# Two-layer encoder with windowed, grouped and memory attention and convolutional feed-forward

A Trainium2 kernel in Tile, and a series of changes to it. Each change is traced through the code, then its result is given.

The kernel runs two encoder layers over 512 tokens of 1024 features, which stay on chip transposed in `xT`. Engine calls are first recorded on a `Tape`, which derives their dependencies and plans an order; `play` then issues them, and the framework supplies semaphores and slots. In the products with weights each fp32 operand is split into a high and a low F32R part, and nearly every such product is three matmuls that accumulate in PSUM. In the feed-forward part the first `N_PLAIN` blocks are computed directly and the others by `up(n)`, with seven half-size products, the last of which, together with `up_finish`, runs inside the next `up`, if there is one. The gated results `acts` 0 to 15 lie mostly in the eight slots of the `ring` tiles and are read in groups of four by four `down_grouped` calls each; the last six go to `down` or `down_last`.

## The inputs

The reference program's inputs, by name, type and shape:

~~~text
x: float32 [1, 512, 1024]
mem: float32 [1, 256, 1024]
norm_mix: float32 [2, 1024]
w_in: float32 [2, 1024, 2304]
na_rpb: float32 [2, 8, 15, 31]
gqa_q_norm: float32 [2, 64]
gqa_k_norm: float32 [2, 64]
w_out: float32 [2, 1024, 1024]
norm_mem_q: float32 [2, 1024]
norm_mem_kv: float32 [2, 1024]
w_mem_q: float32 [2, 1024, 512]
w_mem_kv: float32 [2, 1024, 1024]
w_mem_o: float32 [2, 512, 1024]
norm_ffn: float32 [2, 1024]
w_up: float32 [2, 1024, 5632]
conv_w: float32 [2, 3, 5632]
conv_b: float32 [2, 5632]
w_down: float32 [2, 2816, 1024]
norm_final: float32 [1024]
~~~

## The kernel

This version passes the check below. Parts that the changes do not touch are left out, as marked.

~~~python
import re
from contextlib import ExitStack
import numpy as np
import concourse.bass as bass
import concourse.tile as tile
from concourse import mybir
from concourse.masks import make_identity
from concourse._compat import with_exitstack
F32 = mybir.dt.float32
F32R = mybir.dt.float32r
AF = mybir.ActivationFunctionType
ALU = mybir.AluOpType
AX = mybir.AxisListType
PSUM = bass.MemoryType.PSUM
DRAM = bass.MemoryType.DRAM
P = 128
S = 512
D = 1024
DEPTH = 2
GW = 64
ROWS = 8
NB = S // P
KC = D // P
HD = 64
MEMN = 256
MB = MEMN // P
D_FF = 2816
NF = D_FF // P
N_GROUPED = 16
N_PLAIN = 6
N_COLS = 256
BEHIND = 5
EPS = 1e-6
BIG = 3.0e38
MASKED = -1.0e30
HALVES = [slice(S // 2, S), slice(0, S // 2)]
FIRST = [HALVES[0], (0, 0, 1), (1, 0, 1), (2, 0, 1), HALVES[1], 1, (0, 1, 1), (1, 1, 1), (2, 1, 1), 2]
for k in range(2, KC, 2):
    FIRST += [*[(u, k, 2) for u in range(3)], *range(k + 1, min(k + 3, KC))]
WIN = [0, 64, 192, 256]
WTYPE = [0, 1, 1, 2]
NA_ORDER = [("q", 0), ("k", 0), ("q", 1), ("k", 1), ("v", 0), ("q", 2), ("k", 2), ("q", 3), ("k", 3)]
G_MIX, G_MQ, G_MKV, G_FFN, CW, CB = 0, 8, 16, 24, 32, 32 + 6 * NF
NPAR = CB + 2 * NF
NA_FILL = 2050
GQA_FILL = [1850] * 16 + [3450, 2900, 2400, 2400]
MEM_FILL = [1, 1, 2, 2, 1, 3, 1, 3, 1, 3, 1]
N_ROWS = 3
LATE = 3600
N_RAW, N_W, AHEAD, AHEAD_HELD, N_WARM, N_LATE, N_FIRST = 3, 4, 2, 5, 7, 4, (12, 22)
def behind(n):
    return [] if n < N_PLAIN else range(0 if n == N_PLAIN else n - BEHIND, min(n - BEHIND + 1, N_GROUPED))
ENGINES = range(5)
E_PE, E_ACT, E_DVE, E_POOL, E_SP = ENGINES
HANDOVER, LANDING, IN_FLIGHT, GRACE = 40.0, 1800.0, 8, 140.0
IN_PSUM = ("mm", "sc", "tr")
TWO_INPUTS = ("tensor_add", "tensor_sub", "tensor_mul", "tensor_tensor", "scalar_tensor_tensor")
FAST = ("tensor_scalar", "tensor_copy")
ASIDE = {"mm": 1, "r": 9, "t": 9, "s": 9}
PLANS = [((60.0, 300.0, 300.0, 300.0, 0.0), 300, margin, ASIDE, 3) for margin in (40.0, 80.0, 120.0)]
def columns(ap):
    n = 1
    for _, c in ap.ap[1:]:
        n *= c
    return n
def run(ap):
    n = 1
    for step, c in reversed(ap.ap[1:]):
        if step != n:
            break
        n *= c
    return n
def tag_of(tensor):
    return re.sub(r"(_\d+)+$", "", tensor.name)
class Step:
    __slots__ = ("i", "engine", "name", "call", "reads", "writes", "busy", "length", "moved", "shared", "needs", "frees",
                 "after", "leads", "opens", "tiles")
    def __init__(self, i, engine, name, call, args, kwargs):
        self.i, self.engine, self.name, self.call = i, engine, name, (call, args, kwargs)
        self.reads, self.writes = [], []
        for n, a in [*enumerate(args), *kwargs.items()]:
            if hasattr(a, "tensor") or type(a).__name__ == "Tile":
                a = a if hasattr(a, "ap") and not callable(a.ap) else a[:]
                (self.writes if n in (0, "out", "accum_out") else self.reads).append(a)
        self.needs, self.frees, self.after, self.leads = set(), set(), set(), set()
        self.opens, self.tiles, self.moved = [], [], 0
        if name == "dma_start":
            self.busy = self.length = 450.0
            to, source = self.writes[0], self.reads[0] if self.reads else None
            runs = min(run(a) for a in (to, source) if a is not None)
            inside = source is not None and type(source.tensor).__name__ == type(to.tensor).__name__ == "Tile"
            rate = 205.0 if to.shape[0] < P or inside else 285.0 if runs < 256 else 340.0 if runs < 512 else 375.0
            self.moved = 4 / rate
            for c in to.shape:
# ... lines 95 to 99 left out
        ends = self.reads[:: max(1, len(self.reads) - 1)] if name in TWO_INPUTS else self.reads[:1] + self.writes
        self.shared = engine == E_POOL and columns(self.writes[0]) > 8 or (
            engine == E_DVE and (name in TWO_INPUTS or name in FAST and (name == "tensor_copy" or columns(self.writes[0]) > 4))
            and all(tag_of(a.tensor) not in IN_PSUM for a in ends))
    def times(self):
        n = max(columns(a) for a in (self.writes if self.engine == E_PE else self.reads + self.writes))
        if self.engine == E_PE:
# ... lines 107 to 109 left out
            return busy, busy + 170.0
        narrow = min(a.ap[0][1] for a in self.writes) < P
        if self.engine == E_ACT:
            busy = 68.0 + 0.805 * n if any(tag_of(a.tensor) in IN_PSUM for a in self.reads) else 85.0 + 0.855 * n
# ... lines 114 to 130 left out
class Taped:
    def __init__(self, tape, engine, calls):
        self.tape, self.engine, self.calls, self.ns = tape, engine, calls, 0.0
    def __getattr__(self, name):
        return lambda *a, **k: self.tape.take(self.engine, name, getattr(self.calls, name), a, k)
    def matmul(self, out, lhsT, rhs, **k):
        n = 1
        for d in rhs.shape[1:]:
            n *= d
        self.ns += max(107.0, (n + 32) / 2.4)
        self.tape.take(self.engine, "matmul", self.calls.matmul, (out, lhsT, rhs), k)
class Tape:
    def __init__(self):
        self.steps, self.tag, self.users, self.opened = [], {}, {}, {}
        self.written, self.read, self.in_order = {}, {}, None
    def take(self, engine, name, call, args, kwargs):
# ... lines 147 to 155 left out
        for x in s.needs:
            self.steps[x].frees.add(s.i)
        for x in s.after:
            self.steps[x].leads.add(s.i)
        self.steps.append(s)
    def touch(self, s, a, writes):
# ... lines 162 to 171 left out
        if t.name not in s.tiles:
            s.tiles.append(t.name)
            self.users[t.name].append(s.i)
            s.after.add(self.users[t.name][0])
        last, readers = self.written[t.name], self.read[t.name]
        part = np.zeros(last.shape, bool)
        if self.tag[t.name] in IN_PSUM:
            part[:] = writes = True
        else:
            at = np.array([a.offset % row])
            for step, c in a.ap[1:]:
                at = (at[:, None] + (np.arange(c) * step)[None, :]).ravel()
            p = a.offset // row
            part[p // 32 : (p + a.ap[0][1] - 1) // 32 + 1, at] = True
        s.needs.update(int(x) for x in np.unique(last[part]) if x >= 0)
        if not writes:
# ... lines 188 to 190 left out
        for x in list(readers):
            if x != s.i and (readers[x] & part).any():
                s.needs.add(x)
                readers[x] = readers[x] & ~part
                if not readers[x].any():
                    del readers[x]
        last[part] = s.i
    def due(self, start, rank):
        later = [[] for _ in self.steps]
        for tag, tiles in self.opened.items():
            tiles = sorted(tiles, key=lambda t: rank[self.users[t][0]])
            for a, b in zip(tiles, tiles[self.bufs.get(tag, len(tiles)) :]):
                first = self.users[b][0]
                for x in self.users[a]:
                    if rank[x] < rank[first]:
                        later[x].append(first)
        at, now = [0.0] * len(self.steps), 0.0
        by_rank = sorted(self.steps, key=lambda s: rank[s.i])
        for s in by_rank:
            if s.engine == E_PE:
                now = start[s.i]
            at[s.i] = now + 30000.0 * (s.engine != E_PE)
        for s in reversed(by_rank):
            long = HANDOVER + (s.busy + LANDING + s.moved if s.moved else s.length)
            for x in s.frees:
                same = self.steps[x].engine == s.engine and not s.moved
                at[s.i] = min(at[s.i], at[x] - (s.busy if same and s.engine == E_PE else long))
            for x in s.leads:
                at[s.i] = min(at[s.i], at[x])
            for x in later[s.i]:
                at[s.i] = min(at[s.i], at[x] - long)
        return at
    def run(self, due, rank, patience, ahead, margin=0.0, aside={}, order=None, rng=None):
        steps = self.steps
        todo = [len(s.needs) + len(s.after) for s in steps]
        start, ready, free = [-1.0] * len(steps), [0.0] * len(steps), [0.0] * 5
        taken, open_to = [], [[] for _ in ENGINES]
        program = [[] for _ in ENGINES]
        for i in order or sorted(range(len(steps)), key=lambda i: rank[i]):
            program[steps[i].engine].append(i)
        head = [0] * 5
        slow = [1.0] * len(steps) if rng is None else [1.0 + 0.04 * rng.random() * (s.engine != E_PE) for s in steps]
        late = [margin] * len(steps) if rng is None else [80.0 * rng.random() for _ in steps]
        for s in steps:
            if not todo[s.i]:
                open_to[s.engine].append(s.i)
        slots = {tag: [0.0] * self.bufs.get(tag, len(o)) for tag, o in self.opened.items()}
        left = {t: len(u) for t, u in self.users.items()}
        waiting = {tag: sorted(o, key=lambda t: rank[self.users[t][0]]) for tag, o in self.opened.items()}
        ends = {}
        pool = vector = memory = 0.0
        flying = [0.0] * IN_FLIGHT
        def room(s):
            t = 0.0
            for x in s.opens:
                tag = self.tag[x]
                n = len(slots[tag])
                if not n or not order and x != waiting[tag][0] and (n <= aside.get(tag, n) or x not in waiting[tag][:5]):
                    return None
                t = max(t, min(slots[tag]))
            return t
        for _ in steps:
            best = None
            for e in ENGINES:
                if order or e == E_PE:
                    while head[e] < len(program[e]) and start[program[e][head[e]]] >= 0:
                        head[e] += 1
# ... lines 258 to 342 left out
    def play(self, tc):
# ... lines 344 to 347 left out
        for i in self.plan():
            call, args, kwargs = self.steps[i].call
            call(*args, **kwargs)
            while n < len(issued):
                if type(issued[n]).__name__ != "BassTilePoolBoundary":
                    if issued[n].engine in last:
                        tc.add_manual_dep(issued[n], last[issued[n].engine], follows, reason="planned")
# ... lines 355 to 357 left out
    def __init__(self, parts, first):
        self.parts, self.first = parts, first
    def __getitem__(self, i):
        return self.parts[self.first + i]
class Late:
    def __init__(self, pe):
        self.pe, self.todo = pe, []
    def __call__(self, n, fn):
        self.todo.append((self.pe.ns + n * LATE, fn))
    def tick(self):
        now = [e for e in self.todo if e[0] <= self.pe.ns]
        self.todo = [e for e in self.todo if e[0] > self.pe.ns]
        for _, fn in now:
            fn()
    def force(self):
        self.todo.sort(key=lambda e: e[0])
        if self.todo:
            self.todo.pop(0)[1]()
    def flush(self):
        while self.todo:
            self.force()
class Filler:
    def __init__(self, pe, late, *gens):
        self.pe, self.late, self.gens, self.owed, self.gate = pe, late, list(gens), 0.0, None
    def closed(self):
        return not self.gens or self.gate is not None and not self.gate()
    def step(self, n):
        while n > 0 and not self.closed():
            try:
                self.gate = next(self.gens[0])
                n -= 1
                self.late.tick()
            except StopIteration:
                self.gens.pop(0)
    def run(self, ns):
        self.owed += ns
        self.late.tick()
        while self.owed > 0 and not self.closed():
            t = self.pe.ns
            self.step(1)
            self.owed -= self.pe.ns - t
    def finish(self):
        while self.gens:
            while self.closed():
                assert self.late.todo
                self.late.force()
            self.step(1 << 30)
        self.late.flush()
# ... lines 406 to 415 left out
def encoder_kernel(ctx: ExitStack, tc: tile.TileContext, t: dict, out: list):
    nc = tc.nc
    tape = Tape()
    PE, ACT, DVE, POOL, SP = (
        Taped(tape, e, calls) for e, calls in zip(ENGINES, (nc.tensor, nc.scalar, nc.vector, nc.gpsimd, nc.sync)))
    late = Late(PE)
    LO_A, SUMS, LO_S = DVE, POOL, DVE
    cpool = ctx.enter_context(tc.tile_pool(name="cpool", bufs=1))
    xpool = ctx.enter_context(tc.tile_pool(name="xpool", bufs=1))
    wpool = ctx.enter_context(tc.tile_pool(name="wpool", bufs=N_W))
    rpool = ctx.enter_context(tc.tile_pool(name="rpool", bufs=23))
    tpool = ctx.enter_context(tc.tile_pool(name="tpool", bufs=14))
    spool = ctx.enter_context(tc.tile_pool(name="spool", bufs=24))
    psum = ctx.enter_context(tc.tile_pool(name="psum", bufs=2, space=PSUM))
    uid = [0]
    def nm(s):
        uid[0] += 1
        return f"{s}_{uid[0]}"
    def rtile(shape, dt=F32R):
        return rpool.tile([P, *shape], dt, tag="r", name=nm("r"), padded_shape=[P, *pad(shape)])
    def pad(shape):
        n = 1
        for s in shape[1:]:
            n *= s
        return [1024 // n, *shape[1:]]
    def rpair():
        hl = rtile((2, S))
        return hl[:, 0, :], hl[:, 1, :]
    def tmp(shape=(S,)):
        return tpool.tile([P, *shape], F32, tag="t", name=nm("t"))
    def small(n):
        return spool.tile([P, n], F32, tag="s", name=nm("s"), padded_shape=[P, 16])
    def ps(tag, bufs):
        return psum.tile([P, S], F32, tag=tag, name=nm(tag), bufs=bufs)
# ... lines 450 to 455 left out
    def raw_tile():
# ... lines 457 to 459 left out
        else:
            raw = wpool.tile([P, nk, ncol], F32, tag="raw", name=nm("raw"), bufs=N_RAW)
        raws.append(raw)
        return raw, src
    def emit_raw():
        SP.dma_start(*raw_tile())
    def operand_of(v, tile, sub):
        w = tile.rearrange("p (n k) c -> p n k c", n=2)
        ACT.copy(w[:, 0], v)
        sub.tensor_sub(w[:, 1], v, f(w[:, 0]))
        return [(w[:, 0, k], w[:, 1, k]) for k in range(4)]
    def wtile(tag):
        return wpool.tile([P, KC, P], F32R, tag=tag, name=nm(tag))
# ... lines 473 to 484 left out
    def emit_split(act=ACT, cuts=2):
# ... lines 486 to 500 left out
        else:
            hi = wpool.tile([P, nk, ncol], F32R, tag="hi", name=nm("hi"))
            lo = wpool.tile([P, nk, ncol], F32R, tag="lo", name=nm("lo"))
# ... lines 504 to 525 left out
    def stored(*shape):
        nonlocal at
        n = P * int(np.prod(shape))
        at += n
        v = t["w"][at - n : at]
        return v.rearrange("(p k c) -> p k c", p=P, c=shape[1]) if shape[1:] else v.rearrange("(p c) -> p c", p=P)
# ... lines 532 to 535 left out
    def get_wide(name):
        return [get_w((name, kq), min(AHEAD, 3 - kq)) for kq in range(4)]
    def mm3(ps, ah, al, bh, bl, start, stop):
        PE.matmul(ps, ah, bh, start=start, stop=False)
        PE.matmul(ps, ah, bl, start=False, stop=False)
        PE.matmul(ps, al, bh, start=False, stop=stop)
    def gemm_T(ps, w, ops, ks, first, last, c=slice(0, P)):
        wh, wl = w
        for k in ks:
            mm3(ps, wh[:, k, c], wl[:, k, c], *ops[k], k == first, k == last)
    xpair = [xpool.tile([P, 2, S + 1], F32, tag=f"x{c}", name=f"xT{c}") for c in range(KC // 2)]
    xg0 = [xpair[c // 2][:, c % 2] for c in range(KC)]
    xT = [x[:, 0:S] for x in xg0]
    par = cpool.tile([P, DEPTH, NPAR], F32, name="par")
    first = nc.const_aps.tensor(0.0, (P, P), F32)
    ones = cpool.tile([P, 1], F32, name="ones")
# ... lines 552 to 565 left out
    qkg = cpool.tile([P, DEPTH, 2, HD], F32, name="qkg")
    gcol = cpool.tile([P, KC], F32, name="gcol")
    geps = cpool.tile([P, 2, NB], F32, name="geps")
    minus = cpool.tile([P, DEPTH, 3 * NF], F32, name="minus")
# ... lines 570 to 576 left out
    ident = cpool.tile([P, P], F32, name="ident")
    tape.take(E_POOL, "make_identity", lambda out: make_identity(nc, out), (ident[:],), {})
    sel = cpool.tile([P, P], F32, name="sel")
# ... lines 580 to 582 left out
    mask = cpool.tile([P, 4], F32, name="mask")
    DVE.tensor_reduce(mask, ident.rearrange("p (a c) -> p a c", c=32), axis=AX.X, op=ALU.add)
    mhalf = cpool.tile([P, 8], F32, name="mhalf")
# ... lines 586 to 597 left out
    def by_block(v, nb, op):
        for a in range(4):
            q = slice(32 * a, 32 * a + 32)
            op(q, v[q].rearrange("p (b a) -> p a b", a=4)[:, a])
    def rsqrt(v, n):
        r = small(n)
        POOL.tensor_tensor(r, v, mhalf[:, :n], op=ALU.pow)
        return r
    def apart(r, nb):
        e = small(4 * nb)
        POOL.tensor_tensor(e.rearrange("p (b a) -> p b a", a=4), r.unsqueeze(2).to_broadcast([P, nb, 4]),
                           mask.unsqueeze(1).to_broadcast([P, nb, 4]), op=ALU.mult)
        return e
    def along(rep, e, n):
        pr = ps_t()[:, 0 : n // 32]
        PE.matmul(pr, sel, e, start=True, stop=True)
        DVE.transpose(rep.rearrange("p (j c) -> p j c", c=32), pr.unsqueeze(2).to_broadcast([P, n // 32, 32]))
    class Norm:
        def __init__(self, gcol=None, l=None, cols=slice(0, S)):
            self.gcol, self.l, self.acc, self.last, self.cols, self.n = gcol, l, None, None, cols, cols.stop - cols.start
            if gcol is not None:
                self.hi, self.lo = [xpool.tile([P, KC, S], F32R, tag="xg", name=nm("xg"), bufs=2) for _ in range(2)]
                self.ops = [(self.hi[:, c, :], self.lo[:, c, :]) for c in range(KC)]
        def close(self, c, pm):
            DVE.tensor_add(pm, pm, xT[c])
            DVE.tensor_copy(xT[c], pm)
            self.operand(c, src=pm)
            self.square(c)
        def operand(self, c, act=ACT, src=None, dve=DVE, hi_only=False, lo_only=False):
            src = xT[c] if src is None else src
            g = par[:, self.l, self.gcol + c : self.gcol + c + 1] if self.l or self.gcol != G_MIX else xg0[c][:, S : S + 1]
# ... lines 629 to 659 left out
        def spread(self):
            self.rep = tpool.tile([P, self.n], F32, tag="rep", name=nm("rep"), bufs=1)
# ... lines 662 to 674 left out
    def normalise(e, sums, col, eng=DVE):
        eng.tensor_scalar(e, e, sums[:, col : col + 1], 1.0, op0=ALU.mult, op1=ALU.mult)
    def split_out(o32):
        hi, lo = rpair()
        ACT.copy(hi, o32)
        POOL.tensor_sub(lo, o32, f(hi))
        return hi, lo
    def load_mem():
        raw = [rtile((4, MEMN), F32) for _ in range(2)]
        for i in range(2):
            SP.dma_start(raw[i], t["memT"][:, 4 * i : 4 * i + 4])
        return raw
# ... lines 687 to 704 left out
    mem_rstd = cpool.tile([P, MB], F32, name="mem_rstd")
    mem_rep = cpool.tile([P, MEMN], F32, name="mem_rep")
# ... lines 707 to 730 left out
    for n in FIRST:
# ... lines 732 to 738 left out
        if u == len(ready):
            ready.append(tuple(wpool.tile([P, KC, P], F32R, tag=tag, name=nm(tag)) for tag in ("hi", "lo")))
# ... lines 741 to 751 left out
    for l in range(DEPTH):
# ... lines 753 to 755 left out
        def load_bias(p):
            bias[p] = [rtile((4, 256), F32) for _ in range(2)]
            for j in range(2):
                SP.dma_start(bias[p][j][:, 0:3, :], t["bias"][l, 2 * p + j])
# ... lines 760 to 771 left out
            def evict():
                mix.spread()
                for u in range(3):
                    split_qk(*NA_ORDER[u], pms[u])
# ... lines 776 to 816 left out
            def double():
                for k, (r, o) in zip(kt, rows):
                    SP.dma_start(f(k[o]), f(k[r]))
            if not near:
                double()
        def split_q(pm, st):
            halves = [(st[:, j], slice(64 * j, 64 * j + 64), slice(64 - 64 * j, 128 - 64 * j)) for j in range(2)]
            for v, r, o in halves:
                ACT.copy(v[r], pm[r])
            for v, r, o in halves:
                DVE.tensor_sub(v[o], pm[r], f(v[r]))
# ... lines 828 to 845 left out
        def straddle(vs):
            for b in range(NB - 1):
                for to, block in ((0, b), (64, b + 1)):
                    SP.dma_start(f(vs[4 + b][to : to + 64]), f(vs[block][64 - to : 128 - to]))
# ... lines 850 to 936 left out
            def table(c, d):
                v = gtab[0][:, which, c, b, d]
                if which:
                    return v.unsqueeze(2).to_broadcast([P, 2, 2, d.stop - d.start])
                return v.unsqueeze(1).to_broadcast([P, 8, d.stop - d.start])
# ... lines 942 to 987 left out
            def turn():
                tr = ps_t()
                for b in range(NB):
                    PE.transpose(tr[:, b * P : (b + 1) * P], keys[b // 2][:, b % 2], ident)
                gk.extend(rtile((2, S)) for _ in range(2))
                split_k(tr, gk, False)
# ... lines 994 to 1010 left out
        def gqa_turn_q(b, tq):
            tr = ps_t()
            for i in range(4):
                PE.transpose(tr[:, i * P : (i + 1) * P], tq[:, i * P : (i + 1) * P], ident)
            gq[b] = rtile((2, 4, P))
            split_q(tr.rearrange("p (i n) -> p i n", i=4), gq[b])
# ... lines 1017 to 1033 left out
        def gqa_normalise(u):
            es, sums = ga[u]
            DVE.reciprocal(sums, sums)
            for j in range(2):
                normalise(es[j], sums, j, POOL)
            ga[u] = es
        def gqa_transpose_p(u):
            es = ga.pop(u)
            i, b = divmod(u, NB)
            if b == 0:
                ws = [xpool.tile([P, KC, S], F32R, tag="xg", name=nm("xg"), bufs=2) for _ in range(2)]
# ... lines 1045 to 1070 left out
            def split():
                ACT.copy(parts[4 + i][0], o32)
                POOL.tensor_sub(parts[4 + i][1], o32, f(parts[4 + i][0]))
                whole[i] = True
# ... lines 1075 to 1087 left out
        def close_rows(n, ops, ready, norm):
            w, rows = [], []
            yield lambda: ready(1)
            for m in range(n):
                if m % 2 == 0:
# ... lines 1093 to 1095 left out
                yield
            yield lambda: ready(2)
            for pm, ws, c in rows:
                gemm_T(pm, ws, ops, [2], 0, 3, c)
            yield lambda: ready(3)
            norm = norm()
            def begin(m):
                if m // 2 == len(w):
                    w.append(get_w(("outg", 0, m // 2)))
                rows.append((ps_mm(), w[m // 2], slice(P * (m % 2), P * (m % 2) + P)))
                gemm_T(*rows[m][:2], ops, range(3), 0, 3, rows[m][2])
# ... lines 1107 to 1114 left out
        def memory_keys():
            yield lambda: len(mops) == KC
            for h in range(4):
                if h % 2 == 0:
# ... lines 1119 to 1151 left out
        attn_fill = Filler(
            PE, late, *([project_first(), *units[3:]] if l == 0 else units), gqa_project_kv(), gqa_project_q(),
            out_na(), memory_keys(), memory_values(),
            close_rows(2, PartsView(parts, 4), lambda k: whole[k], lambda: nns.append(Norm(G_MQ, l)) or nns[0]))
        attn_fill.step(N_FIRST[l])
        prepare = Filler(PE, late, memory_prepare(l))
# ... lines 1158 to 1167 left out
        while None in gq:
            if attn_fill.closed():
                late.force()
            else:
                attn_fill.step(1)
        weave(4 * NB, [(2, gqa_transpose_p), (1, gqa_normalise), (0, gqa_scores), (3, lambda u: gqa_values(u, 0)),
                       (4, lambda u: gqa_values(u, 1)), None], attn_fill.run, lambda s: [GQA_FILL[s]])
        attn_fill.finish()
        nn = nns[0]
        mq = nn
# ... lines 1178 to 1190 left out
        def mem_scores(u):
            h, bp = divmod(u, 2)
            sc = ps_s().rearrange("p (i n) -> p i n", i=2)
            for i in range(2):
# ... lines 1195 to 1206 left out
        def mem_normalise(u):
            e, sums = ma[u]
            DVE.reciprocal(sums, sums)
            for i in range(2):
                normalise(e[:, i, :], sums, i)
            ma[u] = e
        def mem_transpose(u):
            h, bp = divmod(u, 2)
            e = ma.pop(u)
            if bp == 0:
# ... lines 1217 to 1223 left out
        def mem_values(u):
            h, bp = divmod(u, 2)
            if bp == 0:
                return
# ... lines 1228 to 1234 left out
        def mem_rows():
            w, rows = [], []
            for k in range(3):
                yield lambda: mo[k] is not None
                for m in range(N_ROWS):
                    if k == 0:
# ... lines 1241 to 1245 left out
            for m in (N_ROWS, N_ROWS + 1):
# ... lines 1247 to 1250 left out
                yield
            yield lambda: mo[3] is not None
            for m in range(KC):
                if m == len(rows):
# ... lines 1255 to 1265 left out
        weave(8, [(2, mem_transpose), (1, mem_normalise), (0, mem_scores), (3, mem_values), None], fill.step,
              lambda s: [MEM_FILL[s]])
        fill.finish()
        ffn = nn
        acts = {}
        rows = lambda v: v.rearrange("p (c r) -> p r c", r=ROWS)
        lines = lambda v: v.rearrange("p (r c) -> p r c", r=ROWS)
        def up_project(j, side, ks, us):
            if us[side] is None:
                us[side] = get_w(("up", j, side)), ps_mm() if j < 2 else ps_t() if side else ps_s()
            w, pm = us[side]
            gemm_T(pm, w, ffn.ops, ks, 0, KC - 1)
        def up_first():
            us = [[None] * 2 for _ in range(N_PLAIN)]
            up_project(0, 0, range(KC - 1), us[0])
            ffn.stat()
            ffn.spread()
            up_project(0, 1, range(KC - 1), us[0])
            for side in range(2):
                up_project(0, side, [KC - 1], us[0])
            up_project(1, 0, range(KC), us[1])
            built = operands()
            next(built)
            up_project(1, 1, range(KC), us[1])
            def finish(j):
                pms = [pm for _, pm in us[j]]
                for pm in pms:
                    DVE.tensor_mul(lines(pm), lines(pm), rows(ffn.rep))
                up_finish(j, pms)
            for j in range(2, N_PLAIN):
                for side in range(2):
                    up_project(j, side, range(KC), us[j])
                next(built, None)
                if j < 4:
                    finish(j)
            for j in (0, 1, *range(4, N_PLAIN)):
                finish(j)
        H = S // 2
        right = {n: [None] * 4 for n in ("11", "21", "22", "t1", "t2", "t3", "t4")}
        def operands():
            base = []
            for c in range(4):
                xs = []
                for k in (c, c + 4):
                    v = tmp()
                    DVE.scalar_tensor_tensor(lines(v), rows(xT[k]), par[:, l, G_FFN + k : G_FFN + k + 1], rows(ffn.psum),
                                             op0=ALU.mult, op1=ALU.mult)
                    xs.append(v)
                a, b = xs
                i = c % 2
                if i == 0:
                    base = [rtile((4, H)) for _ in range(3)]
                pair = lambda t: t[:, 2 * i : 2 * i + 2].rearrange("p n q -> p (n q)")
                ACT.copy(pair(base[0]), b)
                POOL.tensor_sub(pair(base[1]), b, f(pair(base[0])))
                ACT.copy(base[2][:, i], a[:, :H])
                DVE.tensor_sub(base[2][:, 2 + i], a[:, :H], f(base[2][:, i]))
                right["21"][c], right["22"][c] = ((base[0][:, 2 * i + n], base[1][:, 2 * i + n]) for n in range(2))
                right["11"][c] = base[2][:, i], base[2][:, 2 + i]
                one, two = tmp((2, H)), tmp((2, H))
                POOL.tensor_sub(one[:, 0], a[:, :H], a[:, H:])
                DVE.scalar_tensor_tensor(one[:, 1], one[:, 0], -1.0, b[:, H:], op0=ALU.mult, op1=ALU.subtract)
                POOL.tensor_sub(two[:, 0], b[:, H:], a[:, H:])
                DVE.scalar_tensor_tensor(two[:, 1], one[:, 1], -1.0, b[:, :H], op0=ALU.mult, op1=ALU.subtract)
                hi, lo = rtile((4, H)), rtile((4, H))
                for n, v in ((0, one), (2, two)):
                    ACT.copy(hi[:, n : n + 2], v)
                    DVE.tensor_sub(lo[:, n : n + 2], v, f(hi[:, n : n + 2]))
                for n, name in enumerate(("t1", "t2", "t3", "t4")):
                    right[name][c] = hi[:, n], lo[:, n]
                yield
        def product(pm, a, b, start):
            for k in range(4):
                ah, al = a[k]
                bh, bl = right[b][k]
                PE.matmul(pm, ah, bh, start=start and k == 0, stop=False, skip_group_check=True)
                PE.matmul(pm, ah, bl, start=False, stop=False, skip_group_check=True)
                PE.matmul(pm, al, bh, start=False, stop=k == 3, skip_group_check=True)
        left, pairs = [], []
        def take_pair(j):
            get_w(("up", j, 0))
            pairs.append(get_w(("up", j, 1)))
        def up(j):
            if not pairs:
                take_pair(j)
            w = pairs.pop()
            gate, val = ps_s(), ps_t()
            x, y, v = val[:, :H], gate[:, :H], gate[:, H:]
            sums, p5 = tmp((2, H)), tmp((H,))
            product(x, w["11"], "11", True)
            ACT.copy(sums[:, 0], x)
            product(y, w["12"], "21", True)
            finish_up()
            product(v, w["s1"], "t1", True)
            ACT.copy(p5, v)
            product(x, w["s2"], "t2", False)
            ACT.copy(sums[:, 1], x)
            product(v, w["s4"], "22", False)
            DVE.tensor_add(gate, gate, sums.rearrange("p n q -> p (n q)"))
            product(x, w["s3"], "t3", False)
            DVE.tensor_add(val[:, H:], x, p5)
            def last():
                product(x, w["22"], "t4", False)
                up_finish(j, [gate, val], True)
            left.append(last)
        def finish_up():
            while left:
                left.pop(0)()
        def up_finish(j, us, turned=False):
            cs = []
            for side in range(2):
                ch = side * NF + j
                u = us[side]
                w = [par[:, l, CW + i * 2 * NF + ch : CW + i * 2 * NF + ch + 1] for i in range(3)]
                if turned and side:
                    w = [minus[:, l, i * NF + j : i * NF + j + 1] for i in range(3)]
                cc = tmp()
                ACT.activation(cc, u, AF.Identity, bias=par[:, l, CB + ch : CB + ch + 1], scale=w[1])
                DVE.scalar_tensor_tensor(cc[:, 1:], u[:, : S - 1], w[0], cc[:, 1:], op0=ALU.mult, op1=ALU.add)
                DVE.scalar_tensor_tensor(cc[:, : S - 1], u[:, 1:], w[2], cc[:, : S - 1], op0=ALU.mult, op1=ALU.add)
                cs.append(cc)
            ACT.activation(cs[0], cs[0], AF.Silu)
            DVE.tensor_mul(cs[0], cs[0], cs[1])
            if j < N_GROUPED and j not in (2, 3):
                if not ring:
                    ring.extend(xpool.tile([P, KC, S], F32R, tag="xg", name=nm("xg"), bufs=2) for _ in range(2))
                acts[j] = [v[:, j % KC] for v in ring]
            else:
                acts[j] = rpair()
            hi, lo = (rows(v) for v in acts[j])
            ACT.copy(hi, lines(cs[0]))
            DVE.tensor_sub(lo, lines(cs[0]), f(hi))
        ring = []
        def down_grouped(g, m):
            wh, wl = get_w(("down", g, m))
            for i in range(2):
                pm = ps_mm()
                for k in range(4):
                    mm3(pm, wh[:, 4 * i + k], wl[:, 4 * i + k], *acts[4 * g + k], k == 0, k == 3)
                at = xT[m + 4 * i]
                DVE.tensor_add(at, at, pm)
        def down(j0, nj):
            ops = [acts[j] for j in range(j0, j0 + nj - 1)]
            n0 = 3
            opened = []
            for m in range(n0):
                pm = ps_mm()
                w = get_w(("down", m))
                gemm_T(pm, w, ops, range(nj - 1), 0, nj - 1)
                opened.append((pm, w))
                finish_up()
            ops.append(acts[j0 + nj - 1])
            for m in range(KC):
                if m < n0:
                    pm, w = opened[m]
                    gemm_T(pm, w, ops, [nj - 1], 0, nj - 1)
                else:
                    pm = ps_mm()
                    gemm_T(pm, get_w(("down", m)), ops, range(nj), 0, nj - 1)
                nn.close(m, pm)
        def down_last(j0, nj):
# ... lines 1427 to 1431 left out
            def part(k, c, n):
                i, hl = c // 512, ws[k // 2 + 3 * (c // 512)]
                return [w[:, k % 2, c - 512 * i : c - 512 * i + n] for w in hl]
            norm = Norm(cols=cs)
            rows = []
            for m in range(KC):
# ... lines 1438 to 1441 left out
                def products(i, ks):
                    for k in ks:
                        ah, al = ops[k]
                        mm3(rows[i], *part(k, P * i, P), ah[:, cs], al[:, cs], k == 0, k == nj - 1)
# ... lines 1446 to 1449 left out
                for i in [m] if not late else range(N_LATE) if m == N_LATE - 1 else []:
# ... lines 1451 to 1453 left out
                    norm.square(i)
                    DVE.tensor_scalar(xT[i][:, cs], xT[i][:, cs], gcol[:, i : i + 1], 1.0, op0=ALU.mult, op1=ALU.mult)
            banks = {}
            def begin(r, i):
                pm = banks[r, i] = ps_mm() if r else ps_s()
                for c in range(4):
                    PE.matmul(pm[:, c * P : (c + 1) * P], xT[4 * i + c][:, N_COLS + P * r : N_COLS + P * r + P], ident,
                              start=c == 0, stop=False, is_transpose=True)
            def closing(r, i, ks):
                at = slice(N_COLS + P * r, N_COLS + P * r + P)
                for k in ks:
                    ah, al = ops[k]
                    mm3(banks[r, i], ah[:, at], al[:, at], *part(k, 512 * i, 512), False, k == nj - 1)
            sums = [small(2) for _ in range(2)]
            ys = [rtile((2, 512), F32) for _ in range(2)]
            firsts = [small(1) for _ in range(2)]
            def squares(r, i):
                sq = tmp()
                ACT.activation(sq, banks[r, i], AF.Square, accum_out=sums[r][:, i : i + 1])
                if i == 0:
                    DVE.tensor_mul(ys[r][:, 0], banks[r, 0], gains[:, :512])
                    DVE.tensor_scalar(firsts[r], sums[r][:, 0:1], 1.0 / D, EPS, op0=ALU.mult, op1=ALU.add)
            def scaled(r):
                dev, rstd, y = small(1), small(1), ys[r]
                to = out[1][P * r : P * r + P]
                ACT.activation(dev, sums[r][:, 1:2], AF.Sqrt, bias=firsts[r], scale=1.0 / D)
                DVE.reciprocal(rstd, dev)
                DVE.scalar_tensor_tensor(y[:, 1], banks[r, 1], rstd, gains[:, 512:], op0=ALU.mult, op1=ALU.mult)
                SP.dma_start(to[:, 512:], y[:, 1])
                ACT.activation(y[:, 0], y[:, 0], AF.Copy, scale=rstd)
# ... lines 1484 to 1497 left out
                else:
                    DVE.tensor_mul(xk, xk, norm.psum)
                if k % 2:
                    SP.dma_start(out[0][(k - 1) * P : (k + 1) * P].rearrange("(i p) c -> p i c", p=P), xpair[k // 2][:, :, cs])
            begin(1, 0)
            closing(1, 0, range(nj))
            scaled(0)
            squares(1, 0)
            begin(1, 1)
            closing(1, 1, range(nj))
            squares(1, 1)
            scaled(1)
        up_first()
        for n in range(N_PLAIN, NF):
            up(n)
            for r in behind(n):
                down_grouped(*divmod(r, 4))
        if l + 1 < DEPTH:
            nn = Norm(G_MIX, l + 1)
            down(N_GROUPED, NF - N_GROUPED)
        else:
            down_last(N_GROUPED, NF - N_GROUPED)
    tape.play(tc)
def _head_order():
    return np.arange(HD).reshape(2, 2, HD // 4).transpose(1, 0, 2).reshape(HD)
def _rope_tables():
    tok = np.arange(S)
    col, row = tok // ROWS, tok % ROWS
    pos = np.stack([row, col], axis=-1).astype(np.float32)
    nf = HD // 4
    inv = np.float32(10000.0) ** (-np.arange(nf, dtype=np.float32) / np.float32(nf))
    ang = (pos[:, :, None] * inv.astype(np.float32)).astype(np.float32)
    c, s = np.cos(ang).reshape(S, 2 * nf).T, np.sin(ang).reshape(S, 2 * nf).T
    tab = np.stack([np.concatenate([c, c]), np.concatenate([s, -s])])
    tab = tab.reshape(2, HD, NB, P).transpose(3, 0, 2, 1)
    return np.ascontiguousarray(tab.astype(np.float32))
def weights():
    def cols(key, name, k0, nk, c0, ncol, eng="P"):
        return key, name, l, np.arange(k0 * P, (k0 + nk) * P).reshape(nk, P).T, c0, ncol, eng
    def wide(key, name, c0, eng="PPPP"):
        return [cols((key, kq), name, 2 * kq, 2, c0, 512, eng[kq]) for kq in range(4)]
    def up(j):
        return [cols(("up", j, i), "w_up", 0, KC, i * D_FF + P * j, P, "D" if j in (1, 2) else "P") for i in range(2)]
    def placed(key, name, ks, at, eng):
        rows = (np.array(ks)[:, None] * P + np.arange(P)).T
        return key, name, l, rows, np.array(at), P, eng
    def pair(j):
        gate, val = P * j, D_FF + P * j
        k = list(range(KC))
        return [placed(("up", j, 0), "w_up", k, [gate] * 4 + [val] * 4, "A"),
                placed(("up", j, 1), "w_up", k, [val] * 4 + [gate] * 4, "B")]
    def grouped(g, m):
        return placed(("down", g, m), "w_down", [*range(4 * g, 4 * g + 4)] * 2, [P * m] * 4 + [P * (m + 4)] * 4, "P")
    blocks = []
    for l in range(DEPTH):
        for n, p in NA_ORDER:
            if n == "v":
                blocks += wide("v", "w_in", 1024, "DPDP")
            else:
                eng = "Dx" if l == 0 and (n, p) in NA_ORDER[:3] else "P"
                blocks.append(cols((n, p), "w_in", 0, KC, (0 if n == "q" else 512) + P * p, P, eng))
        for kh in range(2):
            blocks.append(cols(("gkv", kh), "w_in", 4 * kh, 4, 2048, 256))
        blocks += wide("gq", "w_in", 1536)
        for mp in range(4):
            blocks.append(cols(("outn", mp), "w_out", 0, 4, 256 * mp, 256))
        for m in range(4):
            blocks.append(cols(("memk", m), "w_mem_kv", 0, KC, P * m, P))
        blocks += wide("memv", "w_mem_kv", 512)
        p = np.arange(P)[:, None]
        rows = 512 + 256 * (p // HD) + HD * np.arange(4) + p % HD
        for mp in range(4):
            blocks.append((("outg", 0, mp), "w_out", l, rows, 256 * mp, 256, "P"))
        for h in range(4):
            blocks.append(cols(("memq", h), "w_mem_q", 0, KC, P * h, P))
        for mp in range(4):
            blocks.append(cols(("memo", 0, mp), "w_mem_o", 0, 4, 256 * mp, 256))
        for n in range(NF):
            blocks += up(n) if n < N_PLAIN else pair(n)
            blocks += [grouped(*divmod(r, 4)) for r in behind(n)]
        j0, nj = N_GROUPED, NF - N_GROUPED
        if l + 1 < DEPTH:
            blocks += [cols(("down", m), "w_down", j0, nj, P * m, P) for m in range(KC)]
            continue
        for n in range(6):
            blocks.append(cols(("down", n), "w_down", j0 + 2 * (n % 3), 2, 512 * (n // 3), 512, "P" if n < 2 else "Pr"))
    return blocks
def _in_order():
    order = _head_order()
    heads = [1536 + HD * h for p in range(4) for h in (p, p + 4)] + [2048, 2048 + HD]
    return np.concatenate([np.arange(1536), *[h + order for h in heads], np.arange(2176, 2304)])
def _bias_index():
    q = np.arange(P)
    k = np.arange(256)
    ro = (k % ROWS)[None, :] - (q % ROWS)[:, None] + ROWS - 1
# ... lines 1593 to 1599 left out
def kernel(**inputs):
# ... lines 1601 to 1603 left out
    L = DEPTH
    def chunks(v):
        return v.reshape(L, -1, P).transpose(2, 0, 1)
# ... lines 1607 to 1620 left out
    a["w_in"] = a["w_in"][:, :, _in_order()]
    blocks = [
        a[name][l, rows][:, :, c0 : c0 + ncol] if np.ndim(c0) == 0 else
        np.stack([a[name][l, rows[:, i], c : c + ncol] for i, c in enumerate(c0)], axis=1)
        for _, name, l, rows, c0, ncol, _ in weights()]
    x = np.concatenate([a["x"].reshape(ROWS, GW, D).transpose(2, 1, 0).reshape(D, S), a["norm_mix"][0][:, None]], axis=1)
    def piece(n):
        if isinstance(n, tuple):
            return blocks[n[0]][:, n[1] : n[1] + n[2]]
        return x[n * P : n * P + P] if isinstance(n, int) else x[:P, n.start : n.stop + (n.stop == S)]
    arrays["w"] = np.concatenate([v.ravel() for v in [*map(piece, FIRST), *blocks[3:]]])
    arrays = {f"in_{n}": np.ascontiguousarray(v) for n, v in arrays.items()}
    nc = bacc.Bacc("TRN2", target_bir_lowering=False, num_devices=1, dynamic_dma_scratch_size=1024)
    t = {n[3:]: nc.dram_tensor(n, v.shape, mybir.dt.from_np(v.dtype), kind="ExternalInput").ap() for n, v in arrays.items()}
    out = [nc.dram_tensor(f"out_{i}", v, F32, kind="ExternalOutput").ap() for i, v in enumerate(((D, N_COLS), (S - N_COLS, D)))]
# ... lines 1636 to 1641 left out
~~~

## The check

Each version is built for the chip and then run in the instruction-level simulator with its race detector on. The run must end, and the outputs must be finite and agree with the reference within bounds. A version can fail by a data race (a PSUM bank conflict among them), a semaphore race, a deadlock, NaN or inf, wrong values, a read of memory that it has not written, or a refusal by the build. The simulator fills memory that was never written with NaN and refuses most reads of bytes that still belong to an earlier tile. Tile gives a tile its slot at its first write; tiles of one tag take their slots in the order in which the code first writes them, while other ready work may be reordered; a deadlock over slots is found when the kernel is built.

## Change 1, to the kernel above

~~~diff
--- before.py
+++ after.py
@@ -29,7 +29,7 @@
 N_GROUPED = 16
 N_PLAIN = 6
 N_COLS = 256
-BEHIND = 5
+BEHIND = 6
 EPS = 1e-6
 BIG = 3.0e38
 MASKED = -1.0e30
~~~

The change raises `BEHIND` from 5 to 6, so that `behind(n)` issues most `down_grouped` blocks one `up(n)` later. Two things are to be checked: whether `behind` still yields all sixteen blocks, once each, before `n` reaches `NF`, and whether each `ring` slot `j % KC` still holds its `acts` when the last `down_grouped` of their group reads it, given the `up_finish` of block `j + KC`.

With `BEHIND = 6`, `behind(6)` is `range(0, 1)`, and each later n gives the single block n - 6, up to block 15 at n = 21. That is sixteen blocks for sixteen values of n, all below `NF` = 22. `weights()` walks the same `behind(n)`, so the weight stream matches.

`up(n)` calls `finish_up()`, which runs the `last` that `up(n - 1)` left, and with it `up_finish(n - 1)`. So `up_finish(8)` runs inside `up(9)` and writes `acts[8]` into `ring` slot 8 % 8 = 0, where `acts[0]` lies. Block r = 3, `down_grouped(0, 3)`, now comes at n = 9, after `up(9)`.

The recorded order puts that write before the read, so nothing races: the matmuls wait for the write and multiply the weights of row block 0 by activations of block 8. `xT[3]` and `xT[7]` receive wrong sums. Block 7, at n = 13, likewise reads slot 4 after `up_finish(12)` has replaced `acts[4]`; block 3 is met first, being issued four steps earlier.

Verdict: it gives wrong values.

Result: the version gave wrong values.

~~~text
output 0 (1, 512, 1024): relative error 1.903e-01 (under 2e-2 is asked for); farthest at (0, 230, 2): 1.3366608619689941 for -4.827587604522705
~~~

## Change 2, to the kernel above

~~~diff
--- before.py
+++ after.py
@@ -1381,8 +1381,13 @@
                     w = [minus[:, l, i * NF + j : i * NF + j + 1] for i in range(3)]
                 cc = tmp()
                 ACT.activation(cc, u, AF.Identity, bias=par[:, l, CB + ch : CB + ch + 1], scale=w[1])
-                DVE.scalar_tensor_tensor(cc[:, 1:], u[:, : S - 1], w[0], cc[:, 1:], op0=ALU.mult, op1=ALU.add)
-                DVE.scalar_tensor_tensor(cc[:, : S - 1], u[:, 1:], w[2], cc[:, : S - 1], op0=ALU.mult, op1=ALU.add)
+                for wi, dst, src in (
+                    (w[0], slice(8, S), slice(0, S - 8)),
+                    (w[0], slice(1, 8), slice(S - 8, S - 1)),
+                    (w[2], slice(0, S - 8), slice(8, S)),
+                    (w[2], slice(S - 8, S - 1), slice(1, 8)),
+                ):
+                    DVE.scalar_tensor_tensor(cc[:, dst], u[:, src], wi, cc[:, dst], op0=ALU.mult, op1=ALU.add)
                 cs.append(cc)
             ACT.activation(cs[0], cs[0], AF.Silu)
             DVE.tensor_mul(cs[0], cs[0], cs[1])
~~~

The change replaces the two one-column-shifted tap instructions in `up_finish` by four, which shift by eight columns and treat the first and last eight columns separately. Two things are to be checked: whether the four slices give each column of `cc` each of its outer taps exactly once, save at the sequence's ends, and whether neighbouring tokens lie eight columns apart in `u` and `cc`.

The two `w[0]` instructions write columns 8 to 511 and 1 to 7 of `cc`, so columns 1 to 511 get that tap once. The two `w[2]` instructions write 0 to 503 and 504 to 510. Only column 0 lacks the first tap and column 511 the second, which suits the ends of a sequence.

The host stores `x` through `.transpose(2, 1, 0)`, so token 64r + c is column 8c + r of `xT`, and there neighbours are eight columns apart. But `operands` writes `lines(v)` from `rows(xT[k])`: column 64r + c of `v` takes column 8c + r of `xT`. The entries of `right` are halves of these tiles, or sums and differences of halves, so `gate` and `val`, the `u` of `up_finish` for the blocks of `up`, stand in token order. `ACT.copy(hi, lines(cs[0]))`, with `hi` from `rows(v)`, turns the order back only after the taps.

In `u` and `cc` neighbours are therefore one column apart. Column 100 now receives columns 92 and 108 instead of 99 and 101, and columns 1 to 7 receive 504 to 510. Each feed-forward channel convolves the wrong tokens.

Verdict: it gives wrong values.

Result: the version gave wrong values.

~~~text
output 0 (1, 512, 1024): relative error 4.952e-01 (under 2e-2 is asked for); farthest at (0, 410, 176): 3.78322696685791 for -5.622677326202393
~~~

## Change 3, to the kernel above

~~~diff
--- before.py
+++ after.py
@@ -48,8 +48,10 @@
 N_ROWS = 3
 LATE = 3600
 N_RAW, N_W, AHEAD, AHEAD_HELD, N_WARM, N_LATE, N_FIRST = 3, 4, 2, 5, 7, 4, (12, 22)
+SLOTS = {j: j % KC if j < 8 or j > 11 else (3, 0, 1, 2)[j - 8] for j in range(N_GROUPED) if j != 3}
 def behind(n):
-    return [] if n < N_PLAIN else range(0 if n == N_PLAIN else n - BEHIND, min(n - BEHIND + 1, N_GROUPED))
+    at = lambda r: r + BEHIND + (r < 4)
+    return [r for r in range(N_GROUPED) if at(r) == n]
 ENGINES = range(5)
 E_PE, E_ACT, E_DVE, E_POOL, E_SP = ENGINES
 HANDOVER, LANDING, IN_FLIGHT, GRACE = 40.0, 1800.0, 8, 140.0
~~~

The change adds a table `SLOTS` and rewrites `behind` so that block `r` falls at `r + BEHIND`, one step later for the first four. Two things are to be checked: whether the main loop and `weights()` both take the grouped blocks in the same order, and whether the `ring` slot of `acts[0]` is still intact when the fourth `down_grouped` of its group reads it.

`at(r)` is r + 6 for r = 0 to 3 and r + 5 from r = 4 on. Steps 6, 7 and 8 get blocks 0, 1 and 2, step 9 gets `[3, 4]`, and steps 10 to 20 get blocks 5 to 15. The main loop and `weights()` both iterate over `behind(n)` after the pair of step n, so both take block 3 and then block 4 after pair 9. The streams agree.

`up_finish` still places its result by `acts[j] = [v[:, j % KC] for v in ring]`; the new table has no part in that line. `up(9)` calls `finish_up()`, which runs the `last` of `up(8)` and so `up_finish(8)`. Its `ACT.copy(hi, lines(cs[0]))` and the `tensor_sub` after it fill slot 0 of both `ring` tiles, the very views that `acts[0]` names.

Block 3, `down_grouped(0, 3)`, is recorded after `up(9)`. For k = 0 its matmuls pair the weights of row block 0 with activations of block 8. `acts[1]` is intact until `up(10)`, and 2 and 3 have their own tiles. The sums added to `xT[3]` and `xT[7]` are wrong.

Verdict: it gives wrong values.

Result: the version gave wrong values.

~~~text
output 0 (1, 512, 1024): relative error 1.336e-01 (under 2e-2 is asked for); farthest at (0, 505, 71): -5.514432430267334 for 0.3081779181957245
~~~
